# A change to a kernel

A Trainium2 kernel in Tile. Each change is traced through the code before it is run; then its result is given, and at the end why.

## The inputs

From the reference program:

~~~python
D_MODEL = 2048
BATCH = 1
SEQ = 256
DEPTH = 2
CHUNK = 64
Q_BLOCK = 128
N_MIXERS = 2
CONV_WIDTH = 31
N_HEADS = 16
QK_NOPE_DIM = 128
QK_ROPE_DIM = 64
V_HEAD_DIM = 128
Q_LORA_RANK = 512
KV_LORA_RANK = 512
D_FF = 4 * D_MODEL
ROPE_THETA = 10000.0
NORM_EPS = 1e-6
LN_EPS = 1e-5
N_CONV_LAYERS = (DEPTH + 1) // 2
N_MLA_LAYERS = DEPTH // 2
kernel_name = "hybrid_conformer_conv_mla_sqrelu_trunk"
_drawn_inputs = setup_inputs
def setup_inputs(seed: int = 0) -> dict:
    key = jax.random.key(seed)
    ks = iter(jax.random.split(key, 32))
    f32 = jnp.float32
    def dense(shape, fan_in):
        return jax.random.normal(next(ks), shape, f32) * (fan_in ** -0.5)
    def gain(shape):
        return 1.0 + 0.02 * jax.random.normal(next(ks), shape, f32)
    def bias(shape):
        return 0.02 * jax.random.normal(next(ks), shape, f32)
    Nc, Nm, D = N_CONV_LAYERS, N_MLA_LAYERS, D_MODEL
    x = jax.random.normal(next(ks), (BATCH, SEQ, D), f32)
    positions = jnp.broadcast_to(jnp.arange(SEQ, dtype=jnp.int32)[None, :], (BATCH, SEQ))
    return {
        "x": x,
        "positions": positions,
        "norm_mixer_g": gain((DEPTH, D)),
        "norm_mlp_g": gain((DEPTH, D)),
        "conv_w_pw1": dense((Nc, D, 2 * D), D),
        "conv_b_pw1": bias((Nc, 2 * D)),
        "conv_w_dw": dense((Nc, CONV_WIDTH, D), CONV_WIDTH),
        "conv_b_dw": bias((Nc, D)),
        "conv_ln_g": gain((Nc, D)),
        "conv_ln_b": bias((Nc, D)),
        "conv_w_pw2": dense((Nc, D, D), D),
        "conv_b_pw2": bias((Nc, D)),
        "mla_w_in": dense((Nm, D, Q_LORA_RANK + KV_LORA_RANK + QK_ROPE_DIM), D),
        "mla_q_norm_g": gain((Nm, Q_LORA_RANK)),
        "mla_kv_norm_g": gain((Nm, KV_LORA_RANK)),
        "mla_w_q_up": dense((Nm, Q_LORA_RANK, N_HEADS * (QK_NOPE_DIM + QK_ROPE_DIM)), Q_LORA_RANK),
        "mla_w_kv_up": dense((Nm, KV_LORA_RANK, N_HEADS * (QK_NOPE_DIM + V_HEAD_DIM)), KV_LORA_RANK),
        "mla_w_o": dense((Nm, N_HEADS * V_HEAD_DIM, D), N_HEADS * V_HEAD_DIM),
        "mlp_w1": dense((DEPTH, D, D_FF), D),
        "mlp_w2": dense((DEPTH, D_FF, D), D_FF),
        "final_norm_g": gain((D,)),
    }
def setup_inputs(seed=0):
    import zlib
    import numpy as np
    out = dict(_drawn_inputs(seed))
    spreads = {}
    factors = {'norm_mixer_g': 4.019,
     'conv_b_pw1': 4.105,
     'conv_ln_g': 3.94,
     'conv_ln_b': 4.626,
     'conv_b_pw2': 2.671,
     'mla_q_norm_g': 8.0,
     'mla_kv_norm_g': 8.0,
     'final_norm_g': 2.905}
    for name, (base, spread) in spreads.items():
        noise = np.random.default_rng([zlib.crc32(name.encode()), seed]).standard_normal(out[name].shape)
        drawn = base * np.exp(spread * noise) if base else spread * noise
        out[name] = __import__('jax').numpy.asarray(drawn.astype(out[name].dtype))
    for name, factor in factors.items():
        out[name] = (out[name] * factor).astype(out[name].dtype)
    return out
~~~

## The kernel

This version passes the check below. Parts that the changes do not touch are left out, as marked.

~~~python
import math
from contextlib import ExitStack
from fractions import Fraction
import concourse.bass as bass
import concourse.tile as tile
from concourse import mybir
from concourse._compat import with_exitstack
from concourse.masks import make_identity
F32 = mybir.dt.float32
F32R = mybir.dt.float32r
BF16 = mybir.dt.bfloat16
I32 = mybir.dt.int32
AF = mybir.ActivationFunctionType
ALU = mybir.AluOpType
AX = mybir.AxisListType
P = 128
D = 2048
KC = D // P
T = 2
S = T * P
FF = 4 * D
NB = 512
NNB = D // NB
W = 31
PAD = W - 1
H = 16
DN = 128
DR = 64
DV = 128
QR = 512
KR = 512
CHUNK = 64
HALVES = 2
PAD_CONST = 24
PAD_SMALL = 32
PAD_RIGHT = 48
PAD_KV = 8
PAD_O = 56
WB = 6
LOOK = WB // 2 - 1
LAST_PE = 22
SIDE = 2
LAST_SIDE = (3, 6, 4)
JOIN = 14
LEAD = 7
# ... lines 46 to 52 stand in the diff
LN_EPS = 1e-5
SCALE = (DN + DR) ** -0.5
NEG = -1.0e30
TWO_PI = 2.0 * math.pi
def two_pi_parts(n, bits=6):
    rest = Fraction("6.283185307179586476925286766559005768394338798750")
    parts, lsb = [], Fraction(1, 8)
    for _ in range(n):
        q = (rest // lsb) * lsb
        parts.append(float(q))
        rest -= q
        lsb /= 1 << bits
    return parts
PI_PARTS = two_pi_parts(9)
@with_exitstack
def trunk_kernel(
    ctx: ExitStack,
    tc: tile.TileContext,
    x: bass.AP,
    positions: bass.AP,
    norm_mixer_g: bass.AP,
    norm_mlp_g: bass.AP,
    conv_w_pw1: bass.AP,
    conv_b_pw1: bass.AP,
    conv_w_dw: bass.AP,
    conv_b_dw: bass.AP,
    conv_ln_g: bass.AP,
    conv_ln_b: bass.AP,
    conv_w_pw2: bass.AP,
    conv_b_pw2: bass.AP,
    mla_w_in: bass.AP,
    mla_q_norm_g: bass.AP,
    mla_kv_norm_g: bass.AP,
    mla_w_q_up: bass.AP,
    mla_w_kv_up: bass.AP,
    mla_w_o: bass.AP,
    mlp_w1: bass.AP,
    mlp_w2: bass.AP,
    final_norm_g: bass.AP,
    inv_freq: bass.AP,
    out: bass.AP,
):
    nc = tc.nc
    PSUM = bass.MemoryType.PSUM
    const = ctx.enter_context(tc.tile_pool(name="const", bufs=1))
    main = ctx.enter_context(tc.tile_pool(name="main", bufs=1))
    wpool = ctx.enter_context(tc.tile_pool(name="wpool", bufs=2))
    small = ctx.enter_context(tc.tile_pool(name="small", bufs=2))
    psum, psum_cx = {}, [ExitStack()]
    def repool(name, **banks):
        psum_cx[0].close()
        psum_cx[0] = ExitStack()
        psum.clear()
        for kind, n in banks.items():
            psum[kind] = psum_cx[0].enter_context(tc.tile_pool(name=kind + name, bufs=n, space=PSUM, reuse_waits="tile"))
    ctx.callback(lambda: psum_cx[0].close())
    const.tile([P, PAD_CONST], F32, name="pad_const")
    small.tile([P, PAD_SMALL], F32, tag="pad_small", name="pad_small", bufs=1)
    edge = ctx.enter_context(tc.tile_pool(name="edge", bufs=1, side="right"))
# ... lines 112 to 114 left out
    def nm(s):
        uid[0] += 1
        return f"{s}_{uid[0]}"
    def acc_tile():
        return psum["acc"].tile([P, NB], F32, tag="acc", name=nm("acc"))
    def tr_tile():
        return psum["tr"].tile([P, NB], F32, tag="tr", name=nm("tr")) if "tr" in psum else acc_tile()
    def load(srcs, nj):
        raw = wpool.tile([P, nj, sum(src.shape[-1] for src in srcs)], F32, tag="raw", name=nm("raw"), bufs=3)
        at = 0
        for src in srcs:
            nc.sync.dma_start(raw[:, :, at : at + src.shape[-1]], src)
            at += src.shape[-1]
        return raw
    def split_half(raw, h, eng):
        _, nj, cols = raw.shape
        js = slice(h * nj // 2, (h + 1) * nj // 2)
        hi = wpool.tile([P, nj // 2, cols], F32R, tag="hi", name=nm("hi"), bufs=WB)
        lo = wpool.tile([P, nj // 2, cols], F32R, tag="lo", name=nm("lo"), bufs=WB)
        nc.scalar.activation(hi, raw[:, js, :], AF.Copy)
        eng.tensor_tensor(lo, raw[:, js, :], hi.bitcast(F32), op=ALU.subtract)
        return hi, lo
    def split(raw, eng):
        half = raw.shape[1] // 2
        parts = [split_half(raw, h, eng) for h in range(2)]
        def at_j(j):
            hi, lo = parts[j // half]
            return hi[:, j % half, :], lo[:, j % half, :]
        return at_j
    def load_split(srcs, nj):
        return split(load(srcs, nj), nc.vector)
    def rows(w, k0, nk, c0, n):
        return w[k0 * P : (k0 + nk) * P, c0 : c0 + n].rearrange(
            "(j p) n -> p j n", p=P
        )
    def mm3(ps, sh, sl, mh, ml, start, stop):
        nc.tensor.matmul(ps, sh, mh, start=start, stop=False)
        nc.tensor.matmul(ps, sl, mh, start=False, stop=False)
        nc.tensor.matmul(ps, sh, ml, start=False, stop=stop)
    def hi_part(ps, hi, scale=1.0):
        nc.scalar.activation(hi, ps, AF.Copy, scale=scale)
    def lo_part(ps, hi, lo, scale=None):
        if scale is None:
            nc.vector.tensor_tensor(lo, ps, hi.bitcast(F32), op=ALU.subtract)
        else:
            nc.vector.scalar_tensor_tensor(
                out=lo, in0=ps, scalar=scale, in1=hi.bitcast(F32), op0=ALU.mult, op1=ALU.subtract
            )
    def rsqrt(ms, n, eps, name):
        v = small.tile([P, n], F32, tag=f"v{name}", name=nm("v"))
        y = small.tile([P, n], F32, tag=f"y{name}", name=nm("y"))
        t = small.tile([P, n], F32, tag=f"t{name}", name=nm("t"))
        nc.vector.tensor_scalar(v, ms, scalar1=eps, scalar2=None, op0=ALU.add)
        nc.scalar.activation(t, v, AF.Sqrt)
        nc.vector.reciprocal(y, t)
        nc.vector.scalar_tensor_tensor(out=t, in0=y, scalar=-0.5, in1=y, op0=ALU.mult, op1=ALU.mult)
        nc.vector.tensor_tensor(t, t, v, op=ALU.mult)
        nc.vector.scalar_tensor_tensor(out=y, in0=t, scalar=1.5, in1=y, op0=ALU.add, op1=ALU.mult)
        return y
    def warm(fn):
        w = small.tile([P, 1], F32, tag="warm", name=nm("warm"))
        nc.scalar.activation(w, ident[:, 0:1], fn)
    def keep_warm(src, n):
        pt = acc_tile()
        for i in range(n):
            nc.tensor.transpose(pt[:, i % 4 * P : (i % 4 + 1) * P], src, ident)
    def rms_rstd(ssq, n_parts, dim, name):
        ms = small.tile([P, T], F32, tag=f"ms{name}", name=nm("ms"))
        if n_parts > 1:
            nc.vector.tensor_reduce(ms, ssq, axis=AX.X, op=ALU.add)
            nc.vector.tensor_scalar(ms, ms, scalar1=1.0 / dim, scalar2=None, op0=ALU.mult)
        else:
            nc.vector.tensor_scalar(ms, ssq[:, :, 0], scalar1=1.0 / dim, scalar2=None, op0=ALU.mult)
        return rsqrt(ms, T, EPS, name)
    def to_T(src, k0, hi, lo, gain, pt=None):
        pt = pt if pt is not None else tr_tile()
        for j in range(2):
            for t in range(T):
                nc.tensor.transpose(
                    pt[:, j * S + t * P : j * S + (t + 1) * P],
                    src[:, t, (k0 + j) * P : (k0 + j + 1) * P],
                    ident,
                )
        ps = [pt[:, j * S : (j + 1) * S] for j in range(2)]
        for j in range(2):
            hi_part(ps[j], hi(k0 + j), gain[:, k0 + j : k0 + j + 1])
        for j in range(2):
            lo_part(ps[j], hi(k0 + j), lo(k0 + j), gain[:, k0 + j : k0 + j + 1])
    repool("c", acc=4, tr=1, sum=3)
    xs = main.tile([P, T, D], F32, name="xs")
    for h in range(2):
        for t in range(T):
            (nc.sync, nc.scalar)[t].dma_start(
                xs[:, t, h * (D // 2) : (h + 1) * (D // 2)],
                x[0, t * P : (t + 1) * P, h * (D // 2) : (h + 1) * (D // 2)],
# ... lines 210 to 214 left out
    def stage_rows(pool, srcs, queue):
        stage = pool.tile([P, P], F32, tag="stage", name=nm("stage"), bufs=6)
# ... lines 217 to 221 left out
    def turn(dst, stage):
        n = dst.shape[-1]
# ... lines 224 to 226 left out
    n_vecs, n_vecs2 = (sum(r for _, r in v) for v in (vec_rows, vec_rows2))
# ... lines 228 to 234 left out
    def right_pool(name, bufs):
        xt_cx[0].close()
        xt_cx[0] = ExitStack()
        return xt_cx[0].enter_context(tc.tile_pool(name=name, bufs=bufs, side="right", reuse_waits="tile"))
    ctx.callback(lambda: xt_cx[0].close())
    def open_xt(name):
        pool = right_pool(name, 1)
        xt[:] = [
            pool.tile([P, KC // NNB, 2 * S], F32R, name=nm("xt")) for _ in range(NNB)
        ]
    xhl = lambda k: xt[k // 4][:, k % 4, :]
    xh = lambda k: xhl(k)[:, :S]
    xl = lambda k: xhl(k)[:, S:]
    open_xt("xt0")
    scratch = main.tile([P, NB], F32, name="scratch")
    xh_kt = lambda k, t: xh(k)[:, t * P : (t + 1) * P]
    xl_kt = lambda k, t: xl(k)[:, t * P : (t + 1) * P]
    def residual_stage(last, gain, r_scale=None):
        ssq = small.tile([P, T, NNB], F32, tag="ssq", name=nm("ssq")) if last else None
        def add(n, ps, t):
            sl = slice(n * NB, (n + 1) * NB)
            if r_scale is None:
                nc.vector.tensor_tensor(xs[:, t, sl], ps[t], xs[:, t, sl], op=ALU.add)
            else:
                nc.vector.scalar_tensor_tensor(
                    out=xs[:, t, sl], in0=ps[t], scalar=r_scale[:, t : t + 1], in1=xs[:, t, sl],
                    op0=ALU.mult, op1=ALU.add,
                )
        def prepare(n, only=None):
            sl = slice(n * NB, (n + 1) * NB)
            if last:
                if gain is not None:
                    for j in range(2):
                        to_T(xs, 4 * n + 2 * j, xh, xl, gain)
                for t in range(T) if only is None else [only]:
                    nc.scalar.activation(scratch, xs[:, t, sl], AF.Square, accum_out=ssq[:, t, n : n + 1])
        return ssq, add, prepare
    def product_A(w, k_lo, nk, hi, lo, add, prepare, blocks=range(NNB), due=(), finish=None, before=None):
        due = list(due)
        for n in blocks:
            ps = [acc_tile() for _ in range(T)]
            n_end = 3 if finish is not None and n == blocks[-1] else 0
            wjs = []
            def products(u, t):
                for j in range(4):
                    k = 4 * u + j
                    mm3(ps[t], hi(k, t), lo(k, t), *wjs[u](j), k == 0, k == nk - 1)
            for u in range(nk // 4):
                wjs.append(load_split([rows(w, k_lo + 4 * u, 4, n * NB, NB)], 4))
                if u < nk // 4 - n_end:
                    for j in range(4):
                        k = 4 * u + j
                        for t in range(T):
                            mm3(ps[t], hi(k, t), lo(k, t), *wjs[u](j), k == 0, k == nk - 1)
                while due:
                    prepare(due.pop(0))
                if u == 0 and n_end:
                    before()
            if n_end:
                for t in range(T):
                    for u in range(nk // 4 - n_end, nk // 4):
                        products(u, t)
                    add(n, ps, t)
                    prepare(n, t)
                    finish(t)
            else:
                for t in range(T):
                    add(n, ps, t)
# ... lines 303 to 465 stand in the diff
        ln_g = vecs2[:, 0:KC]
        ln_b = vecs2[:, KC : 2 * KC]
        g_q = vecs2[:, 2 * KC : 2 * KC + QR // P]
        g_kv = vecs2[:, 2 * KC + QR // P :]
        NW = W * KC // 4
        w_dw = cv.tile([P, W * KC], F32, name="w_dw")
        vecs_rows = stage_rows(cv, vec_rows, nc.scalar)
        xn = cv.tile([P, T, D], F32, tag="tok", name="xn")
        b2 = cv.tile([P, D], F32, name="b2")
        cn = cv.tile([P, T, D], F32, tag="tok", name="cn")
        sh = cv.tile([P, KC, S], F32R, name="sh")
        sl_ = cv.tile([P, KC, S], F32R, name="sl_")
        stats = cv.tile([P, T, KC // 2, 6], F32, name="stats")
        UC = 2
        NU = UC * KC
        raws, wjs = {}, {}
        def conv_load(n):
            if n < NU:
                c, k = n // UC, n % UC * 8
                raws[n] = load(
                    [rows(conv_w_pw1[0], k, 8, c * P, P), rows(conv_w_pw1[0], k, 8, D + c * P, P)], 8
                )
            elif n < NU + KC // 2:
                raws[n] = load([rows(conv_w_pw2[0], 2 * (n - NU), 2, 0, 2 * NB)], 2)
        def conv_half(n, h):
            if n < NU + KC // 2:
                wjs[n, h] = split_half(raws[n], h, nc.gpsimd if 0 < n + h and (n, h) < (NU + 1, 1) else nc.vector)
        def conv_split(n):
            conv_half(n, 0)
            conv_half(n, 1)
        def conv_w(n, j):
            half = raws[n].shape[1] // 2
            hi, lo = wjs[n, j // half]
            return hi[:, j % half, :], lo[:, j % half, :]
        def conv_mm(c, k0, nk=4):
            for k in range(k0, k0 + nk):
                wh, wl = conv_w(UC * c + k // 8, k % 8)
                for b in range(2):
                    bs = slice(b * P, (b + 1) * P)
                    o = pss[c][b][:, :S]
                    nc.tensor.matmul(o, wh[:, bs], xh(k), start=k == 0, stop=False)
                    nc.tensor.matmul(o, wh[:, bs], xl(k), start=False, stop=False)
                    nc.tensor.matmul(o, wl[:, bs], xh(k), start=False, stop=k == KC - 1)
# ... lines 509 to 512 left out
        def sum_tile():
            return psum["sum"].tile([P, NB], F32, tag="sum", name=nm("sum"))
# ... lines 515 to 518 left out
        def glu(c):
            ub = ubs[c] = cv2.tile([P, PAD + S], F32, tag="ub", name=nm("ub"), bufs=3)
            (nc.vector if c == KC - 1 else nc.gpsimd).memset(ub[:, 0:PAD], 0.0)
            sg = cv2.tile([P, S], F32, tag="sg", name=nm("sg"), bufs=1)
            va, ga = pss.pop(c)
            nc.scalar.activation(sg, ga[:, :S], AF.Sigmoid, bias=b_pw1[:, KC + c : KC + c + 1])
            if c == KC - 1:
                nc.vector.scalar_tensor_tensor(
                    out=ub[:, PAD:], in0=va[:, :S], scalar=b_pw1[:, c : c + 1], in1=sg, op0=ALU.add, op1=ALU.mult
                )
            else:
                vb = cv2.tile([P, S], F32, tag="vb", name=nm("vb"), bufs=1)
                nc.scalar.activation(vb, va[:, :S], AF.Identity, bias=b_pw1[:, c : c + 1])
                nc.gpsimd.tensor_tensor(ub[:, PAD:], vb, sg, op=ALU.mult)
        def product(c, w):
            pr = cv2.tile([P, S], F32, tag="tp", name=nm("tp"), bufs=sum(LAST_SIDE))
            nc.scalar.activation(pr, ubs[c][:, w : w + S], AF.Copy, scale=tap(c, w))
            return pr
        def diag(c, w):
            dg = cv2.tile([P, P], F32, tag="dg", name=nm("dg"), bufs=LAST_PE)
            nc.scalar.activation(dg, ident, AF.Copy, scale=tap(c, w))
            return dg
        dgs, last_sum, turns = [], [], {}
        def last_products(w0, w1):
            for w in range(w0, w1):
# ... lines 544 to 546 left out
        def start_sum(c):
# ... lines 548 to 554 left out
            else:
                pcs[c] = acc_tile()[:, :S]
                o = sum_tile()[:, :S]
                last_sum.append(o)
# ... lines 559 to 562 left out
            left[c] = list(range(w + n, W))
            left[c].insert(min(JOIN, len(left[c]) - 1), None)
        def side_sum(c):
            ps = sides[c]
            step = 1
            while step < len(ps):
                for i in range(0, len(ps) - step, 2 * step):
                    nc.gpsimd.tensor_tensor(ps[i], ps[i], ps[i + step], op=ALU.add)
                step *= 2
        def dve_tap(c):
            w = left[c].pop(0)
            out = pcs[c]
            if w is None:
                nc.vector.tensor_tensor(out, out, sides[c][0], op=ALU.add)
                return
            if c == KC - 1 and w == LAST_PE + n_side(c):
                nc.vector.tensor_scalar(
                    out, ubs[c][:, w : w + S], scalar1=tap(c, w), scalar2=b_dw[:, c : c + 1],
                    op0=ALU.mult, op1=ALU.add,
                )
                return
            if not left[c]:
                if c == KC - 1:
                    half = cv2.tile([P, S], F32, tag="half", name=nm("half"), bufs=1)
                    nc.vector.scalar_tensor_tensor(
                        out=half, in0=ubs[c][:, w : w + S], scalar=tap(c, w), in1=out, op0=ALU.mult, op1=ALU.add
                    )
                    nc.vector.tensor_tensor(ca_part(c), last_sum[0], half, op=ALU.add)
                    return
                out = ca_part(c)
            nc.vector.scalar_tensor_tensor(
                out=out, in0=ubs[c][:, w : w + S], scalar=tap(c, w), in1=pcs[c], op0=ALU.mult, op1=ALU.add
            )
        def dve_taps(c, fill):
            n, last = 0, turns.get("last")
            lead = 0 if c in (0, KC - 1) else LEAD
            while sum(len(v) for v in left.values()) > rest(c):
# ... lines 600 to 613 left out
                last = turns["last"] = k
# ... lines 615 to 641 left out
        for i in range(4):
            w_rows.append(cv.tile([P, P], F32, tag="stage", name=nm("stage"), bufs=6))
# ... lines 644 to 648 left out
        with tc.manual_schedule():
# ... lines 650 to 654 left out
            for h in range(2):
                hs = slice(h * D // 2, (h + 1) * D // 2)
# ... lines 657 to 782 left out
            for m in range(NP):
# ... lines 784 to 787 left out
                for j in range(2):
                    k = 2 * m + j
                    wh, wl = conv_w(NU + m, j)
                    for b in range(2):
                        bs = slice(b * NB, (b + 1) * NB)
# ... lines 793 to 799 left out
                sl = slice(i * NB, (i + 1) * NB)
                nc.vector.tensor_tensor(xs[:, t, sl], xs[:, t, sl], b2[:, sl], op=ALU.add)
        ssq, add, prepare = residual_stage(True, g_mlp[0])
# ... lines 803 to 806 left out
    HR = DR // 2
    with tc.tile_pool(name="rt", bufs=1, reuse_waits="tile") as rt:
# ... lines 809 to 817 left out
        MAGIC = 1.5 * 2.0**23
# ... lines 819 to 822 left out
        def turns(dst, src, unit):
            nc.vector.tensor_scalar(
                dst, src, scalar1=1.0 / (TWO_PI * unit), scalar2=MAGIC, op0=ALU.mult, op1=ALU.add
# ... lines 826 to 857 left out
    ssq = mlp(0, ssq, g_mix[1])
    with ExitStack() as cx:
        at = cx.enter_context(tc.tile_pool(name="at", bufs=1, reuse_waits="tile"))
        at2 = cx.enter_context(tc.tile_pool(name="at2", bufs=2, reuse_waits="tile"))
        def rope(dst, src, t, nh, eng):
            a, b = src[:, :, 0:HR], src[:, :, HR:DR]
            cb = cos[:, t : t + 1, :].broadcast_to([P, nh, HR])
            sb = sin[:, t : t + 1, :].broadcast_to([P, nh, HR])
# ... lines 866 to 872 left out
        HG = 4
# ... lines 874 to 878 left out
        units, pieces = [], {}
        def unit(key, srcs, shape):
# ... lines 881 to 889 left out
        def q_units(g):
            hs = slice(g * HG, (g + 1) * HG)
# ... lines 892 to 906 left out
        raws, parts = {}, {}
        def u_load(n):
            if n < len(units):
                srcs, shape = units[n]
                raw = raws[n] = wpool.tile(shape, F32, tag="raw", name=nm("raw"), bufs=3)
# ... lines 912 to 919 left out
        def w_at(key, j):
            n = pieces[key]
            half = units[n][1][1] // 2
            hi, lo = parts[n, j // half]
# ... lines 924 to 974 left out
            return [gp[0].tile([P, HG, S], F32R, tag=tag + c, name=nm(tag + c)) for c in "hl"]
# ... lines 976 to 978 left out
        def kv_piece(g, i, c):
            key = ("kvu", g, i)
# ... lines 981 to 986 left out
            if c < 2:
                o = po[:, :S]
                ns = slice(c * (DN + DV), c * (DN + DV) + DN)
                for j in range(NJ):
                    wh, wl = w_at(key, j)
# ... lines 992 to 995 left out
            else:
# ... lines 997 to 999 left out
                for j in range(NJ):
                    wh, wl = (a.rearrange("p (h n) -> p h n", h=2)[:, :, DN:] for a in w_at(key, j))
                    mm3(o, kvh[:, j, ts], kvl[:, j, ts], wh, wl, j == 0, j == NJ - 1)
                nc.vector.tensor_copy(vvs[g][:, t, 2 * i * DV : 2 * (i + 1) * DV], po[:, : 2 * DV])
        def qn_piece(g, i):
            key = ("qn", g)
# ... lines 1006 to 1011 left out
            for j in range(NJ):
                wh, wl = w_at(key, j)
# ... lines 1014 to 1017 left out
        def qp_piece(g, t):
            key = ("qp", g)
# ... lines 1020 to 1022 left out
            for j in range(NJ):
                wh, wl = w_at(key, j)
# ... lines 1025 to 1029 left out
            hl = qps[g, t] = at2.tile([P, HG, 2, DR], F32R, tag="qhl", name=nm("qhl"))
# ... lines 1031 to 1043 left out
        def qp_turn(g, m):
# ... lines 1045 to 1054 left out
            hs = slice(2 * m, 2 * m + 2)
# ... lines 1056 to 1115 left out
        def o_piece(k):
# ... lines 1117 to 1120 left out
            wh, wl = w_at(("o", m), j)
            for b in range(2):
                bs = slice(b * NB, (b + 1) * NB)
                for t in range(T):
                    mm3(ps_o[b][t], oh_kt(k, t), ol_kt(k, t), wh[:, bs], wl[:, bs], k == 0, k == H - 1)
        with tc.manual_schedule():
# ... lines 1127 to 1133 left out
            ps = [[acc_tile() for _ in range(2)] for _ in range(T)]
            for k in range(KC):
# ... lines 1136 to 1140 left out
                wh, wl = w_at(("kv", u), j)
# ... lines 1142 to 1150 left out
            ps = [acc_tile() for _ in range(T)]
            for k in range(KC):
# ... lines 1153 to 1156 left out
                wh, wl = w_at(("q", u), j)
# ... lines 1158 to 1212 left out
            for g in range(NG):
                for i in range(HG):
                    h = g * HG + i
                    n = -(-len(work) // (HG - i))
                    todo, work = work[:n], work[n:]
# ... lines 1218 to 1245 left out
        ssq, add, prepare = residual_stage(True, g_mlp[1])
# ... lines 1247 to 1255 left out
    def gained(t, n):
        sl = slice(n * NB, (n + 1) * NB)
        nc.vector.tensor_tensor(xs[:, t, sl], xs[:, t, sl], fin["g"][:, sl], op=ALU.mult)
    def finish(ssq, t):
        v = small.tile([P, 1], F32, tag="msf", name=nm("ms"))
        w = small.tile([P, 1], F32, tag="wsf", name=nm("ws"))
        y = small.tile([P, 1], F32, tag="ysf", name=nm("ys"))
        q = small.tile([P, 1], F32, tag="qsf", name=nm("qs"))
        n = NNB - 1
        nc.vector.scalar_tensor_tensor(
            out=part[t], in0=ssq[:, t, n : n + 1], scalar=1.0 / D, in1=part[t], op0=ALU.mult, op1=ALU.add
        )
        n = NNB - 2
        nc.vector.tensor_scalar(v, ssq[:, t, n : n + 1], scalar1=1.0 / D, scalar2=part[t], op0=ALU.mult, op1=ALU.add)
        nc.scalar.activation(w, v, AF.Sqrt)
        nc.vector.reciprocal(y, w)
        nc.vector.scalar_tensor_tensor(out=q, in0=y, scalar=v, in1=y, op0=ALU.mult, op1=ALU.mult)
        nc.vector.tensor_scalar(q, q, scalar1=-0.5, scalar2=1.5, op0=ALU.mult, op1=ALU.add)
        nc.vector.tensor_tensor(y, y, q, op=ALU.mult)
        for n in range(NNB):
            ob = xs[:, t, n * NB : (n + 1) * NB]
            if n >= NNB // 2:
                nc.vector.scalar_tensor_tensor(
                    out=ob, in0=ob, scalar=y, in1=fin["g"][:, n * NB : (n + 1) * NB], op0=ALU.mult, op1=ALU.mult
                )
            else:
                nc.scalar.activation(ob, ob, AF.Copy, scale=y)
            nc.sync.dma_start(out[0, t * P : (t + 1) * P, n * NB : (n + 1) * NB], ob)
    part = []
    def before(ssq):
        for t in range(T):
            m = small.tile([P, 1], F32, tag="msp", name=nm("msp"))
            nc.vector.tensor_reduce(m, ssq[:, t, : NNB // 2], axis=AX.X, op=ALU.add)
            nc.vector.tensor_scalar(m, m, scalar1=1.0 / D, scalar2=EPS, op0=ALU.mult, op1=ALU.add)
            part.append(m)
            for n in range(NNB // 2):
                gained(t, n)
# ... lines 1293 to 1298 left out
def kernel(**inputs):
# ... lines 1300 to 1306 left out
    for name, a in given.items():
        arrays[f"in_{name}"] = a
        args.append(nc.dram_tensor(f"in_{name}", a.shape, mybir.dt.from_np(a.dtype), kind="ExternalInput").ap())
    args.append(nc.dram_tensor("out_0", (1, S, D), F32, kind="ExternalOutput").ap())
# ... lines 1311 to 1314 left out
~~~

## The check

Each version is built for the chip and then run in the instruction-level simulator with its race detector on. The run must end, and the outputs must be finite and agree with the reference within bounds. A version can fail by a data race, a semaphore race, a deadlock, NaN or inf, wrong values, a read of memory that it has not written, or a refusal by the build. The simulator fills memory that was never written with NaN and refuses most reads of bytes that still belong to an earlier tile. Tile gives a tile its slot at its first write; tiles of one tag take their slots in the order in which the code first writes them, while other ready work may be reordered; a deadlock over slots is found when the kernel is built. The race detector takes semaphore waits and drains, with what follows from them, as order. Queue order serves between TensorE's matmuls and transposes, except in the row-tile case below; on another engine it does not order a compute instruction's write after an earlier compute instruction's read, whatever the distance. It also counts as data races, when nothing orders them, two engines on one PSUM bank and 32-partition quadrant, reads included; two matmuls from different row tiles of one tiling mode into one bank and quadrant; and two Pool instructions in which different Q7 cores both read or both write the same 16 partitions, the cores being counted from each operand's start partition. A wait on an engine's compute instruction covers its earlier compute instructions. Most reads of SBUF or PSUM bytes last written under another tensor's name are refused, padding included.

## Change 1, to the kernel above

~~~diff
--- before.py
+++ after.py
@@ -46,7 +46,7 @@
 REST = (16, 18, 22)
 LAST_REST = (20, 17, 0)
 FILL_AT = (5, 15)
-SEVENS = (0, 2, 4, 6, 8, 10, 12)
+SEVENS = (1, 3, 5, 7, 9, 11, 12)
 N_WARM = 14
 N_WARM_LN = (8, 26, 14)
 EPS = 1e-6
@@ -303,163 +303,273 @@
                 due.append(n)
         while due:
             prepare(due.pop(0))
-    def split_part(src, eng):
-        _, nj, cols = src.shape
-        hi = wpool.tile([P, nj, cols], F32R, tag="hi", name=nm("hi"), bufs=WB)
-        lo = wpool.tile([P, nj, cols], F32R, tag="lo", name=nm("lo"), bufs=WB)
-        nc.scalar.activation(hi, src, AF.Copy)
-        eng.tensor_tensor(lo, src, hi.bitcast(F32), op=ALU.subtract)
-        return hi, lo
     NPAIR = FF // P // HALVES // 2
-    seven = lambda p: p in SEVENS
-    LAST_SEVEN = max(p for p in range(NPAIR) if seven(p))
+    LAST_SEVEN = max(SEVENS)
+    N_SEVEN = len(SEVENS)
     A11, A22, A12, S3, S1, S2, S4 = range(7)
-    def down(w, k_lo, hs, xs_add, prepare, pre, mp, finish=None, before=None):
-        for n2 in range(NNB // 2):
+    class Unit:
+        def __init__(self, src, nj, chunks):
+            self.src, self.nj, self.chunks = src, nj, chunks
+    class Chunk:
+        def __init__(self, prep, run, after=(), flush=False):
+            self.prep, self.run, self.after, self.flush = prep, run, after, flush
+    def hi_lo(n):
+        return [wpool.tile([P, n, NB], F32R, tag=c, name=nm(c), bufs=WB) for c in ("hi", "lo")]
+    def split_into(parts, src):
+        nc.scalar.activation(parts[0], src, AF.Copy)
+        nc.vector.tensor_tensor(parts[1], src, parts[0].bitcast(F32), op=ALU.subtract)
+    def stream(units, todo):
+        raws, parts, late = {}, {}, []
+        def start(u):
+            if u < len(units):
+                raws[u] = load([units[u].src], units[u].nj)
+        chunks = [(u, c) for u, unit in enumerate(units) for c in range(len(unit.chunks))]
+        done = [0]
+        def prep():
+            n = done[0]
+            if n == len(chunks):
+                return
+            done[0] += 1
+            u, c = chunks[n]
+            held = late[:]
+            late.clear()
+            if units[u].chunks[c].flush:
+                while held:
+                    held.pop(0)()
+            more = units[u].chunks[c].prep(raws[u], parts.setdefault(u, {}))
+            if more is not None:
+                late.append(more)
+            for fn in held:
+                fn()
+            if c == units[u].last_read:
+                start(u + 3)
+        for u in range(3):
+            start(u)
+        for n, (u, c) in enumerate(chunks):
+            while done[0] < min(n + WB, len(chunks)):
+                prep()
+                if todo:
+                    todo.pop(0)()
+            if done[0] == len(chunks):
+                while late:
+                    late.pop(0)()
+                for fn in todo[: 2 if n < len(chunks) - 1 else None]:
+                    todo.remove(fn)
+                    fn()
+            chunk = units[u].chunks[c]
+            chunk.run(parts[u])
+            todo += chunk.after
+        while todo:
+            todo.pop(0)()
+    def mlp(layer, ssq, next_gain, finish=None, before=None, last_w1=None):
+        w1, w2 = mlp_w1[layer], mlp_w2[layer]
+        units, nkh = [], FF // P // HALVES
+        r2 = small.tile([P, T], F32, tag="r2", name=nm("r2"))
+        made_stage, pre = [], []
+        def up_unit(hs, c0, u, ps, after):
+            def chunk(h):
+                def prep(raw, parts):
+                    parts[h] = hi_lo(2)
+                    split_into(parts[h], raw[:, 2 * h : 2 * h + 2, :])
+                def run(parts):
+                    if not ps:
+                        ps.extend(acc_tile() for _ in range(4))
+                    wh, wl = parts.pop(h)
+                    for j in range(2):
+                        k = 4 * u + 2 * h + j
+                        for b in range(4):
+                            bs = slice(b * P, (b + 1) * P)
+                            nc.tensor.matmul(ps[b], wh[:, j, bs], xhl(k), start=k == 0, stop=False)
+                            nc.tensor.matmul(ps[b][:, :S], wl[:, j, bs], xh(k), start=False, stop=k == KC - 1)
+                return Chunk(prep, run, after if h == 1 else [])
+            unit = Unit(rows(w1, 4 * u, 4, c0, NB), 4, [chunk(h) for h in range(2)])
+            unit.last_read = 1
+            return unit
+        def up_steps(mp, hs, p, ps, b2):
+            held = {}
+            def square():
+                v = mp.tile([P, 2, S], F32, tag="v", name=nm("v"), bufs=2)
+                for b in range(2):
+                    nc.scalar.activation(v[:, b, :], ps[2 * b2 + b][:, S:], AF.Copy)
+                for b in range(2):
+                    nc.vector.tensor_tensor(v[:, b, :], ps[2 * b2 + b][:, :S], v[:, b, :], op=ALU.add)
+                if p in SEVENS:
+                    f = mp.tile([P, 8, P], F32, tag="W", name=nm("W"), bufs=1)
+                    nc.vector.scalar_tensor_tensor(
+                        out=f[:, 0:4, :].rearrange("p (b t) n -> p b (t n)", b=2), in0=v, scalar=0.0, in1=v,
+                        op0=ALU.max, op1=ALU.mult,
+                    )
+                    nc.gpsimd.tensor_tensor(
+                        f[:, 4:6, :], f[:, 0:1, :].broadcast_to([P, 2, P]), f[:, 1:3, :], op=ALU.subtract
+                    )
+                    nc.gpsimd.tensor_tensor(f[:, 6, :], f[:, 1, :], f[:, 5, :], op=ALU.subtract)
+                    nc.gpsimd.tensor_tensor(f[:, 7, :], f[:, 3, :], f[:, 6, :], op=ALU.subtract)
+                    held["src"], shape, tag, n = f[:, 1:8, :], [P, 7, P], "s", N_SEVEN
+                else:
+                    nc.vector.scalar_tensor_tensor(out=v, in0=v, scalar=0.0, in1=v, op0=ALU.max, op1=ALU.mult)
+                    held["src"], shape, tag, n = v, [P, 2, S], "g", NPAIR - N_SEVEN
+                held["hl"] = [mp.tile(shape, F32R, tag=tag + c, name=nm(tag + c), bufs=n) for c in "hl"]
+            def part():
+                hs[p] = held["hl"]
+                split_into(hs[p], held["src"])
+            return square, part
+        def down_units(mp, hs, hf, n2):
+            last = hf == HALVES - 1
+            if last and not made_stage:
+                made_stage.append(residual_stage(True, next_gain, r2))
+            nssq, _, prepare = made_stage[0] if last else (None, None, None)
             na, nb = 2 * n2, 2 * n2 + 1
             banks, seen = {}, set()
             outs = {(1, nb): "P2", (1, na): "Q3", (0, nb): "P4", (0, na): "Q0"}
+            tail = last and n2 == NNB // 2 - 1 and finish is not None
+            kept = []
+            def xs_add(n, src, t):
+                sl = slice(n * NB, (n + 1) * NB)
+                nc.vector.scalar_tensor_tensor(
+                    out=xs[:, t, sl], in0=src, scalar=r2[:, t : t + 1], in1=xs[:, t, sl], op0=ALU.mult, op1=ALU.add
+                )
             def mm(name, sh, sl, mh, ml, stop):
                 if name not in banks:
                     banks[name] = acc_tile()
                 mm3(banks[name], sh, sl, mh, ml, name not in seen, stop)
                 seen.add(name)
-            def plain(p, parts, n, t):
-                for k in range(2):
-                    wh, wl = parts[k]
-                    gh, gl = (a[:, k, t * P : (t + 1) * P] for a in hs[p])
-                    bs = slice((n - na) * NB, (n - na + 1) * NB)
-                    mm(outs[t, n], gh, gl, wh[:, 0, bs], wl[:, 0, bs], p == NPAIR - 1 and k == 1)
+            def plain(p, k, part, n, t):
+                gh, gl = (a[:, k, t * P : (t + 1) * P] for a in hs[p])
+                bs = n - na
+                mm(outs[t, n], gh, gl, part[0][:, bs, :], part[1][:, bs, :], p == NPAIR - 1 and k == 1)
             def early():
                 s1, s5 = (mp.tile([P, NB], F32, tag="v", name=nm("v"), bufs=2) for _ in range(2))
                 uv = mp.tile([P, 2, NB], F32, tag="W", name=nm("W"), bufs=1)
                 u, v = uv[:, 0, :], uv[:, 1, :]
-                nc.scalar.activation(s1, banks["P1"], AF.Copy)
-                nc.scalar.activation(s5, banks["Q5"], AF.Copy)
-                nc.vector.tensor_tensor(u, s1, banks["Q6"], op=ALU.subtract)
-                nc.vector.tensor_tensor(v, u, banks["Q7"], op=ALU.subtract)
-                xs_add(nb, s1, 1)
-                xs_add(nb, v, 0)
-                nc.gpsimd.tensor_tensor(u, s5, u, op=ALU.subtract)
-                nc.gpsimd.tensor_tensor(v, s5, v, op=ALU.subtract)
-                xs_add(na, u, 1)
-                xs_add(na, v, 0)
-            last = finish is not None and n2 == NNB // 2 - 1
-            kept = []
-            for p in range(NPAIR):
-                raw = load([rows(w, k_lo + 2 * p, 2, na * NB, 2 * NB)], 2)
-                if seven(p):
-                    x = raw.rearrange("p j (b n) -> p (j b) n", b=2)
-                    tt = mp.tile([P, 2, NB], F32, tag="T", name=nm("T"), bufs=1)
-                    nc.vector.tensor_tensor(tt, x[:, 0:1, :].broadcast_to([P, 2, NB]), x[:, 1:3, :], op=ALU.add)
-                    one = split_part(x[:, 1:2, :], nc.vector)
-                    t13 = split_part(tt, nc.vector)
-                    for i in range(2):
-                        nc.vector.tensor_tensor(tt[:, i, :], tt[:, 0, :], x[:, 2 + i, :], op=ALU.add)
-                    two = split_part(x[:, 2:4, :], nc.vector)
-                    t24 = split_part(tt, nc.vector)
-                    gh, gl = hs[p]
-                    for name, f, part, i in (
-                        ("P1", A11, one, 0), ("Q5", S1, t13, 0), ("Q7", S3, t13, 1), ("Q6", S2, t24, 0),
-                        ("P4", A22, t24, 1), ("P2", A12, two, 1), ("Q3", S4, two, 0),
-                    ):
-                        mm(name, gh[:, f, :], gl[:, f, :], part[0][:, i, :], part[1][:, i, :],
-                           p == LAST_SEVEN and name in ("P1", "Q5", "Q6", "Q7"))
-                    if p == LAST_SEVEN:
-                        early()
-                else:
-                    parts = [split_half(raw, h, nc.vector) for h in range(2)]
-                    if last and p > LAST_SEVEN:
-                        kept.append((p, parts))
-                    else:
-                        for t in range(T):
-                            for n in (na, nb):
-                                plain(p, parts, n, t)
-                    if p > LAST_SEVEN and pre:
-                        prepare(pre.pop(0))
-            if last:
-                before()
+                def first():
+                    nc.scalar.activation(s1, banks["P1"], AF.Copy)
+                    nc.scalar.activation(s5, banks["Q5"], AF.Copy)
+                    nc.vector.tensor_tensor(u, s1, banks["Q6"], op=ALU.subtract)
+                    nc.vector.tensor_tensor(v, u, banks["Q7"], op=ALU.subtract)
+                def second():
+                    xs_add(nb, s1, 1)
+                    xs_add(nb, v, 0)
+                    nc.gpsimd.tensor_tensor(u, s5, u, op=ALU.subtract)
+                    nc.gpsimd.tensor_tensor(v, s5, v, op=ALU.subtract)
+                def third():
+                    xs_add(na, u, 1)
+                    xs_add(na, v, 0)
+                return [first, second, third]
+            def end():
+                for t, n in ((0, nb), (1, nb), (1, na), (0, na)):
+                    xs_add(n, banks[outs[t, n]], t)
+                if last:
+                    pre.extend((prepare, n) for n in (na, nb))
+            def finale():
+                before(nssq)
                 for t in range(T):
                     for n in (nb, na):
                         for p, parts in kept:
-                            plain(p, parts, n, t)
+                            for k in range(2):
+                                plain(p, k, parts[k], n, t)
                         xs_add(n, banks[outs[t, n]], t)
                         prepare(n, t)
-                    finish(t)
-            else:
-                for t, n in ((0, nb), (1, nb), (1, na), (0, na)):
-                    xs_add(n, banks[outs[t, n]], t)
-                pre += [na, nb]
-        if finish is None:
-            while pre:
-                prepare(pre.pop(0))
-    def mlp(layer, ssq, next_gain, finish=None, before=None, last_w1=None):
+                    finish(nssq, t)
+            def next_prepare():
+                if pre:
+                    fn, n = pre.pop(0)
+                    fn(n)
+            def plain_unit(p):
+                def chunk(k):
+                    def prep(raw, parts):
+                        parts[k] = hi_lo(2)
+                        split_into(parts[k], raw[:, k, :].rearrange("p (b n) -> p b n", b=2))
+                    def run(parts):
+                        if tail and p > LAST_SEVEN:
+                            if k == 0:
+                                kept.append((p, parts))
+                            if p == NPAIR - 1 and k == 1:
+                                finale()
+                            return
+                        for t in range(T):
+                            for n in (na, nb):
+                                plain(p, k, parts[k], n, t)
+                    after = []
+                    if k == 1 and LAST_SEVEN < p < NPAIR - 1:
+                        after = [next_prepare]
+                    if k == 1 and p == NPAIR - 1 and not tail:
+                        after = after + [end]
+                    return Chunk(prep, run, after)
+                return [chunk(k) for k in range(2)], 1
+            def seven_unit(p):
+                x, tt = [], []
+                gh_gl = lambda f: (a[:, f, :] for a in hs[p])
+                def run(names):
+                    def fn(parts):
+                        for name, f, key, i in names:
+                            part = parts[key]
+                            mm(name, *gh_gl(f), part[0][:, i, :], part[1][:, i, :],
+                               p == LAST_SEVEN and name in ("P1", "Q5", "Q6", "Q7"))
+                    return fn
+                def one(raw, parts):
+                    x.append(raw.rearrange("p j (b n) -> p (j b) n", b=2))
+                    tt.append(mp.tile([P, 2, NB], F32, tag="T", name=nm("T"), bufs=1))
+                    parts["one"] = hi_lo(1)
+                    nc.vector.tensor_tensor(
+                        tt[0], x[0][:, 0:1, :].broadcast_to([P, 2, NB]), x[0][:, 1:3, :], op=ALU.add
+                    )
+                    split_into(parts["one"], x[0][:, 1:2, :])
+                def two(raw, parts):
+                    parts["two"] = hi_lo(2)
+                    split_into(parts["two"], x[0][:, 2:4, :])
+                def t13(raw, parts):
+                    parts["t13"] = hi_lo(2)
+                    split_into(parts["t13"], tt[0])
+                    for i in range(2):
+                        nc.vector.tensor_tensor(tt[0][:, i, :], tt[0][:, 0, :], x[0][:, 2 + i, :], op=ALU.add)
+                def t24(raw, parts):
+                    parts["t24"] = hi_lo(2)
+                    return lambda: split_into(parts["t24"], tt[0])
+                return [
+                    Chunk(one, run([("P1", A11, "one", 0)]), flush=True),
+                    Chunk(two, run([("Q3", S4, "two", 0), ("P2", A12, "two", 1)])),
+                    Chunk(t13, run([("Q5", S1, "t13", 0), ("Q7", S3, "t13", 1)])),
+                    Chunk(
+                        t24, run([("Q6", S2, "t24", 0), ("P4", A22, "t24", 1)]),
+                        [lambda: todo_early()] if p == LAST_SEVEN else [],
+                    ),
+                ], 2
+            def todo_early():
+                todo[:0] = early()
+            made = []
+            for p in range(NPAIR):
+                chunks, last_read = seven_unit(p) if p in SEVENS else plain_unit(p)
+                unit = Unit(rows(w2, hf * nkh + 2 * p, 2, na * NB, 2 * NB), 2, chunks)
+                unit.last_read = last_read
+                made.append(unit)
+            return made
         with ExitStack() as cx:
             mp = cx.enter_context(tc.tile_pool(name=f"mp{layer}", bufs=1, reuse_waits="tile"))
-            nkh = FF // P // HALVES
-            r2 = small.tile([P, T], F32, tag="r2", name=nm("r2"))
-            nssq = None
+            todo = []
+            def norm():
+                r = rms_rstd(ssq, NNB, D, "n")
+                nc.vector.tensor_tensor(r2, r, r, op=ALU.mult)
             for hf in range(HALVES):
-                hs = []
+                hs = {}
                 for g in range(nkh // 4):
-                    ps = [acc_tile() for _ in range(4)]
-                    c0 = (hf * nkh + 4 * g) * P
+                    ps = []
                     for u in range(KC // 4):
-                        wj = load_split([rows(mlp_w1[layer], 4 * u, 4, c0, NB)], 4)
-                        for j in range(4):
-                            k = 4 * u + j
-                            wh, wl = wj(j)
-                            for b in range(4):
-                                bs = slice(b * P, (b + 1) * P)
-                                nc.tensor.matmul(ps[b], wh[:, bs], xhl(k), start=k == 0, stop=False)
-                                nc.tensor.matmul(ps[b][:, :S], wl[:, bs], xh(k), start=False, stop=k == KC - 1)
-                    for b2 in range(2):
-                        p = 2 * g + b2
-                        v = mp.tile([P, 2, S], F32, tag="v", name=nm("v"), bufs=2)
-                        for b in range(2):
-                            o = ps[2 * b2 + b]
-                            nc.scalar.activation(v[:, b, :], o[:, S:], AF.Copy)
-                            nc.vector.tensor_tensor(v[:, b, :], o[:, :S], v[:, b, :], op=ALU.add)
-                        if seven(p):
-                            f = mp.tile([P, 8, P], F32, tag="W", name=nm("W"), bufs=1)
-                            nc.vector.scalar_tensor_tensor(
-                                out=f[:, 0:4, :].rearrange("p (b t) n -> p b (t n)", b=2), in0=v, scalar=0.0, in1=v,
-                                op0=ALU.max, op1=ALU.mult,
-                            )
-                            nc.gpsimd.tensor_tensor(
-                                f[:, 4:6, :], f[:, 0:1, :].broadcast_to([P, 2, P]), f[:, 1:3, :], op=ALU.subtract
-                            )
-                            nc.gpsimd.tensor_tensor(f[:, 6, :], f[:, 1, :], f[:, 5, :], op=ALU.subtract)
-                            nc.gpsimd.tensor_tensor(f[:, 7, :], f[:, 3, :], f[:, 6, :], op=ALU.subtract)
-                            src, shape, tag = f[:, 1:8, :], [P, 7, P], "s"
-                            n_tag = sum(seven(q) for q in range(NPAIR))
-                        else:
-                            nc.vector.scalar_tensor_tensor(out=v, in0=v, scalar=0.0, in1=v, op0=ALU.max, op1=ALU.mult)
-                            src, shape, tag = v, [P, 2, S], "g"
-                            n_tag = sum(not seven(q) for q in range(NPAIR))
-                        gh, gl = (
-                            mp.tile(shape, F32R, tag=tag + c, name=nm(tag + c), bufs=n_tag) for c in "hl"
-                        )
-                        nc.scalar.activation(gh, src, AF.Copy)
-                        nc.vector.tensor_tensor(gl, src, gh.bitcast(F32), op=ALU.subtract)
-                        hs.append((gh, gl))
-                if hf == 0:
-                    r = rms_rstd(ssq, NNB, D, "n")
-                    nc.vector.tensor_tensor(r2, r, r, op=ALU.mult)
-                if hf == HALVES - 1 and last_w1 is not None:
-                    last_w1()
-                nssq, _, prepare = residual_stage(hf == HALVES - 1, next_gain, r2)
-                def xs_add(n, src, t):
-                    sl = slice(n * NB, (n + 1) * NB)
-                    nc.vector.scalar_tensor_tensor(
-                        out=xs[:, t, sl], in0=src, scalar=r2[:, t : t + 1], in1=xs[:, t, sl], op0=ALU.mult, op1=ALU.add
-                    )
-                down(
-                    mlp_w2[layer], hf * nkh, hs, xs_add, prepare if hf == HALVES - 1 else lambda *a: None, [], mp,
-                    finish=(lambda t: finish(nssq, t)) if finish is not None and hf == HALVES - 1 else None,
-                    before=lambda: before(nssq),
-                )
-            return nssq
+                        after = []
+                        if u == KC // 4 - 1:
+                            (sa, pa), (sb, pb) = (up_steps(mp, hs, 2 * g + b2, ps, b2) for b2 in range(2))
+                            after = [sa, sb, pa, pb]
+                            if g == nkh // 4 - 1 and hf == 0:
+                                after.append(norm)
+                            if g == nkh // 4 - 1 and hf == HALVES - 1 and last_w1 is not None:
+                                after.append(last_w1)
+                        units.append(up_unit(hs, (hf * nkh + 4 * g) * P, u, ps, after))
+                for n2 in range(NNB // 2):
+                    units += down_units(mp, hs, hf, n2)
+            with tc.manual_schedule():
+                stream(units, todo)
+            for fn, n in pre:
+                fn(n)
+            return made_stage[0][0]
     with ExitStack() as cx:
         cv = cx.enter_context(tc.tile_pool(name="cv", bufs=1, reuse_waits="tile"))
         cv2 = cx.enter_context(tc.tile_pool(name="cv2", bufs=2, reuse_waits="tile"))
~~~

### Trace

1. The hunks in order.
   - `SEVENS` becomes (1, 3, 5, 7, 9, 11, 12). There are still seven of sixteen pairs and the maximum is still 12.
   - `split_part`, `seven` and `down` go. `Unit`, `Chunk`, `hi_lo`, `split_into` and `stream` come in (wpool tags raw, hi, lo).
   - `mlp` is rewritten as a list of units run under `tc.manual_schedule()`. It touches mp tags v, W, T, sh, sl, gh, gl, PSUM tag acc, and small tags, r2 and ssq among them.
   - The down product becomes chunk closures (`plain_unit`, `seven_unit`). The squaring, `early`, `end`, `norm` and `last_w1` go through `todo`.

2. Space. The counts are `n = N_SEVEN` (7) for s and `NPAIR - N_SEVEN` (9) for g. v has 2 slots, W 1, T 1, hi and lo `WB` (6), raw 3. The `hi_lo(2)` tile is 2·512·4 = 4096 bytes, the same as the old halves. Nothing grows.

3. Can the hi/lo ring wait on a later run? `while done[0] < min(n + WB, len(chunks))` preps 0..5 at n=0, then chunk 6 at n=1, after `run` of chunk 0. At most six chunks are live: n..n+5. Middle trip n=100 preps 105, with 99 already run. Last trips prep nothing. The count closes.

4. The deferred split of `t24` changes first-write order. With a = t24 and b = the next plain chunk, b writes its hi first and a second, both inside prep of b at n = b-5. Chunks up to b-6 have run, so two slots are available for the two writes. Chunk a+6 is prepped at n = a+1, after a has run, so a's slot is free then. For the t24 of p=12, a strict rotation would instead offer b's slot, and b has not yet run. Tile takes slots from a free pool, so the free one serves. This is the point that leans most on the allocator.

5. T has one slot. For p=11 followed by p=12, does the new `tt` get written before the old is read? `one` has `flush=True`, so `held.pop(0)()` runs the t24 split before `one` writes the new tt. For p=1, then 2, the split runs in prep of 2's first chunk, well before p=3. Inside `t13`, `split_into` reads tt before the loop overwrites it, as in the old text. Closed.

6. Raw slots. `start(u + 3)` comes after the prep at `last_read`: chunk 1 for up and plain, chunk 2 for a seven. A seven's last raw read is `x[0][:, 2 + i, :]` in `t13`, which is chunk 2; `t24` reads only tt. The reads precede the new load in program order.

7. Up steps, g by g. The eight chunks of the next g pop one todo item each: sa, sb, pa, pb, all gone by the fourth. v: sa and sb take two slots and pa/pb release any plain one. W: two sevens in one pair would make sb wait for W while pa is still to come. The pairs (0,1), (2,3) ... (10,11), (12,13), (14,15) hold at most one seven each, so W is written at most once per pair. The next g's square comes after pa/pb. Closed.

8. PSUM. The removed `down` already held P1, Q5, Q6, Q7, P2, Q3, P4 and Q0 together, so the acc pool must have eight banks here.
   - Up g allocates four at its first run. g-1's four go at sa and sb, so eight is the peak.
   - Up g=7 to down: the first down trip pops sa, then p=0 (plain) opens P2, Q3, P4, Q0. The next pops sb. P1 opens one trip later, at p=1. At most eight are held.
   - n2=0 to n2=1: `first` reads P1, Q5, Q6, Q7. `end` is appended after p=15, k=1.

9. Queue timing after p=12. 13.0 pops `todo_early`, which inserts first, second and third; 13.1 pops first; 14.0 second; 14.1 third; 15.0 and 15.1 pop the two `next_prepare` calls. In n2=0 those find `pre` empty. `end` follows at the next unit's first trip, before its run allocates. So n2=1 starts with every bank read. From hf=0 to up of hf=1 the same holds.

10. The last six chunks of the stream are 13.0..15.1, and `done[0] == len(chunks)` first holds at 13.0. There todo_early is popped, then first and second run; 13.1 runs third. `next_prepare` is appended after 13.1 and 14.1 and runs at 14.0 and 15.0. Its `to_T` may need acc banks; P1, Q5, Q6, Q7 are already read. Closed.

11. Tail of layer 1. `kept` holds the parts of 13, 14 and 15: exactly six hi/lo slots, with no later prep. `finale` runs at 15.1 and calls `before(nssq)`, which reads ssq columns 0 and 1. Both were written by the prepares at 14.0 and 15.0. Then `prepare(n, t)` writes columns 3 and 2 before `finish`. Squares of xs blocks 0 and 1 come before `gained` changes them. Closed.

12. Accumulate flags. `mm3(..., name not in seen, stop)` sets start once per bank, on the first plain chunk for the four outputs and at p=1 for the others. Each accumulator is its own bank, so no start clears another group; the Trainium skill (PSUM) says a first-flag clears the bits of the whole bank. Stop falls on p=15, k=1 in both orders, and on p=12 for P1, Q5, Q6 and Q7.

13. Values. Old: P1←one, Q5/Q7←t13, Q6/P4←t24, P2←two[1], Q3←two[0]; the new tuples agree. `plain` uses `part[0][:, bs, :]` with bs 0 or 1, matching `rearrange("p (b n) -> p b n", b=2)`. Up uses `wh[:, j, bs]` with k = 4u+2h+j, covering 0..15. `early` keeps the same arithmetic.

14. r2 is written by `norm`, the fifth item after the last up of hf=0, so the fifth down trip. Its first reader, `second`, comes dozens of trips later. hs[14] and hs[15] are set by the third and fourth trips. hf=1 has its own dict, and its part writes come after all hf=0 down runs, so the seven and nine slots are free.

15. Engines. The Scalar engine reads a bank's upper half, then Vector reads the lower half after v is written; with b=1 on another bank, no pair overlaps unordered. Each Vector instruction takes one PSUM input. Pool instructions touch f, uv and s5 in SBUF only. The Trainium skill (GPSIMD) warns that consecutive Pool instructions need waits across cores; these all start on partition 0, so each core keeps its own partitions, and Tile supplies the semaphores.

16. xt. Layer 0's prepares overwrite xh/xl only in hf=1's n2=1 or after the stream, when every up run is issued. `last_w1` is queued after the last up run as well; its body and the lines calling `mlp` for layer 1 are left out. Leftover `pre` entries 2 and 3 run after the manual block, before `mlp` returns.

17. Weighing. Every allocation has its previous holder's accesses earlier in code order, so no cycle appears under a fixed order, and no read precedes its write. The riskiest new access is the late t24 split; it closes by `held` with `flush`, and by the run of n before prep of n+6. The forecast is a pass, with residual doubt over slot choice in step 4 and the unseen `last_w1`.

Verdict before the run: it passes the check (chance of passing: 83 in 100).

### Result

The version passed the check.

## Why change 1 passed

A near version read memory that it had not written, or went out of bounds:

~~~text
RuntimeError: Attempt to read data for sbuf tensor ssq_2015_12583 (id: 1721) accessed memory that's potentially conflicting with
  - ssq_476_3871 (line 253, id: 411)
~~~

From that version to this one:

~~~diff
--- before.py
+++ after.py
@@ -354,4 +354,7 @@
                 while late:
                     late.pop(0)()
+                for fn in todo[: 2 if n < len(chunks) - 1 else None]:
+                    todo.remove(fn)
+                    fn()
             chunk = units[u].chunks[c]
             chunk.run(parts[u])
~~~

The fragile place is the end of `stream`. Without the added lines, and until the last chunk has run, queued work is popped only inside `while done[0] < min(n + WB, len(chunks))`. Chunks 13.0 to 15.1 of the last `down_units` are the final six, so the last prep falls on 13.0. That trip still pops `todo_early`, which only puts `first`, `second` and `third` on the list.

From there the added `for fn in todo[: 2 if n < len(chunks) - 1 else None]` does the popping. `first` and `second` run at 13.0, `third` at 13.1, and the two `next_prepare` calls at 14.0 and 15.0. They write columns 0 and 1 of `ssq`, with `accum_out=ssq[:, t, n : n + 1]`, before 15.1 runs `finale`. There `before(nssq)` reads `ssq[:, t, : NNB // 2]`.

The near version lacks that loop. Its prepares stay in `todo` until the closing `while todo`, after `finale`. The read of `ssq_2015_12583` therefore meets a slot that still holds `ssq_476_3871`. The message does not name the reader; the `tensor_reduce` in `before` is the likely one.

The deciding rule comes from the code's own call order: Tile orders conflicting accesses to a tile as the program issues them and cannot move a later write ahead of an earlier read. The message shows the stale slot.

On a chip. No chip run of this version is shown, and a pass in the simulator leaves that open.

The trace in hindsight. The forecast was right. Steps 10 and 11 decided it: they ran the drain for the last six chunks and placed both prepares before `before(nssq)`. The ranking in step 17 put the late t24 split first, while the near run shows the drain as the line that holds.

Step 4 rested on a guess about slot choice. The pass settles that the build found no cycle there, not which slot was taken. Under a strict rotation, for p=12, chunk a+6 would wait for b's matmuls, which the code issues only after that prep; whether the build would accept that is not shown. Step 16 left `last_w1` unseen; the pass shows only that nothing failed in the simulator.

To carry over. When work is moved into a queue that is popped only while later chunks are being prepared, run the last trips, where preparation has stopped, and check that each queued write is issued before the final reader of its tile.
